# A change to a kernel

A Trainium2 kernel in Tile. Each change is traced through the code before it is run; then its result is given, and at the end why.

## The inputs

From the reference program:

~~~python
D_MODEL = 1024
BATCH = 1
SEQ = 1024
DEPTH = 2
N_MIXERS = 2
PLE_DIM = 256
CONV_DIM = D_MODEL
CONV_WIDTH = 31
HEAD_DIM = 64
HEADS_PER_GROUP = 8
DILATION_GROUPS = ((128, 1), (512, 4), (2048, 16))
N_GROUPS = len(DILATION_GROUPS)
QKV_DIM = N_GROUPS * HEADS_PER_GROUP * HEAD_DIM
ATTN_OUT_DIM = HEADS_PER_GROUP * HEAD_DIM
BLOCK = 128
ROPE_THETA = 500000.0
ROT_DIM = HEAD_DIM // 4
EPS = 1e-6
NEG_INF = -1e30
N_CONV_LAYERS = (DEPTH + 1) // 2
N_ATTN_LAYERS = DEPTH // 2
OUT_SCALE = (2.0 * DEPTH) ** -0.5
PLE_SCALE = 0.5
DEPTH_2 = 1
GRID_W = 64
NA_HEADS = 8
NA_HEAD_DIM = 64
NA_WIDTH = NA_HEADS * NA_HEAD_DIM
NA_ROWS = 8
NA_COLS = 16
RET_HEADS = 4
RET_QK_DIM = 64
RET_V_DIM = 2 * RET_QK_DIM
RET_QK_WIDTH = RET_HEADS * RET_QK_DIM
RET_V_WIDTH = RET_HEADS * RET_V_DIM
RET_CHUNK = 128
ROPE_BASE = 10000.0
MIX_WIDTH = NA_WIDTH + RET_V_WIDTH
IN_WIDTH = 3 * NA_WIDTH + 2 * RET_QK_WIDTH + 2 * RET_V_WIDTH
D_FF = 4 * D_MODEL
NEG = -1e30
F32 = jnp.float32
def setup_inputs(seed=0):
    out = dict(first_inputs(seed))
    for name, value in second_inputs(seed + 1).items():
        if name != "x":
            out[name + "_2"] = value
    return out
def setup_inputs(seed=0):
    import zlib
    import numpy as np
    out = dict(_drawn_inputs(seed))
    spreads = {}
    factors = {'norm_g': 8.0,
     'conv_dw_b': 6.37,
     'conv_ln_g': 8.0,
     'conv_ln_b': 8.0,
     'attn_q_norm': 8.0,
     'attn_k_norm': 8.0,
     'ple_norm_g': 64.0,
     'na_rpb_2': 200.0,
     'ret_norm_gain_2': 51.17,
     'norm_mix_2': 10.303,
     'norm_mlp_2': 51.744,
     'norm_final_2': 19.182}
    for name, (base, spread) in spreads.items():
        noise = np.random.default_rng([zlib.crc32(name.encode()), seed]).standard_normal(out[name].shape)
        drawn = base * np.exp(spread * noise) if base else spread * noise
        out[name] = __import__('jax').numpy.asarray(drawn.astype(out[name].dtype))
    for name, factor in factors.items():
        out[name] = (out[name] * factor).astype(out[name].dtype)
    return out
~~~

## The kernel

This version passes the check below. Parts that the changes do not touch are left out, as marked.

~~~python
import math
from contextlib import ExitStack
import numpy as np
import concourse.bass as bass
import concourse.tile as tile
from concourse import mybir
from concourse.masks import make_identity
F32 = mybir.dt.float32
FR = mybir.dt.float32r
BF = mybir.dt.bfloat16
I32 = mybir.dt.int32
AF = mybir.ActivationFunctionType
ALU = mybir.AluOpType
AX = mybir.AxisListType
PSUM = bass.MemoryType.PSUM
P = 128
S = 1024
D = 1024
KT = D // P
NT = S // P
EPS = 1e-6
NEG = -1e30
TAPS = 31
PAD = TAPS - 1
POOL_TAPS = 11
W_SIZE = 1024
W_PAIRS = 5
V_LG, V_LB, V_DB, N_VEC = range(4)
G_N0, G_P0, G_N1, G_P1, G_MIX, G_MLP, G_FIN = range(7)
class Kern:
    def __init__(self, tc, A):
        self.tc, self.nc, self.A = tc, tc.nc, A
        self.uid = 0
        self.dma_rr = 0
    def nm(self, s):
        self.uid += 1
        return f"{s}_{self.uid}"
    def pool(self, ctx, name, side=None, space=None, bufs=1):
        kw = dict(name=name, bufs=bufs, reuse_waits="tile")
        if side is not None:
            kw["side"] = side
        if space is not None:
            kw["space"] = space
        return ctx.enter_context(self.tc.tile_pool(**kw))
    def t(self, pool, shape, dt, tag, bufs=1):
        return pool.tile(shape, dt, tag=tag, name=self.nm(tag), bufs=bufs)
    def split(self, hi, lo, src, hi_eng="act", lo_eng="dve"):
        nc = self.nc
        if hi_eng == "act":
            nc.scalar.activation(hi, src, AF.Copy)
        elif hi_eng == "dve":
            nc.vector.tensor_copy(hi, src)
        else:
            nc.gpsimd.tensor_copy(hi, src)
        eng = nc.vector if lo_eng == "dve" else nc.gpsimd
        eng.tensor_tensor(out=lo, in0=src, in1=hi.bitcast(F32), op=ALU.subtract)
    def mm(self, *shape):
        return self.t(self.psm, list(shape) or [P, 512], F32, "mm", 2)
    def tr(self, *shape):
        return self.t(self.psm, list(shape) or [P, 4, P], F32, "tr", 2)
    def split_ps(self, hi, lo, src, scale=1.0):
        self.nc.scalar.activation(hi, src, AF.Copy, scale=scale)
        if scale == 1.0:
            self.nc.vector.tensor_tensor(out=lo, in0=src, in1=hi.bitcast(F32), op=ALU.subtract)
        else:
            self.nc.vector.scalar_tensor_tensor(out=lo, in0=src, scalar=scale, in1=hi.bitcast(F32),
                                                op0=ALU.mult, op1=ALU.subtract)
    def wpieces(self, src, kt, n, hi_eng="act", lo_eng="dve"):
        nc = self.nc
        per = W_SIZE // n
        got = []
        for k0 in range(0, kt, per):
            kk = min(per, kt - k0)
            st = self.t(self.wpool, [P, W_SIZE], F32, "ws", 2)
            nc.sync.dma_start(st[:, : kk * n], src[:, k0 * n : (k0 + kk) * n])
            pool, bufs = self.wpool, W_PAIRS
            if self.w_turn >= W_PAIRS:
                pool, bufs = self.wmore, self.n_more
            self.w_turn = (self.w_turn + 1) % (W_PAIRS + self.n_more)
            hi = self.t(pool, [P, W_SIZE], FR, "wh", bufs)
            lo = self.t(pool, [P, W_SIZE], FR, "wl", bufs)
            self.split(hi[:, : kk * n], lo[:, : kk * n], st[:, : kk * n], hi_eng, lo_eng)
            for k in range(kk):
                got.append((hi[:, k * n : (k + 1) * n], lo[:, k * n : (k + 1) * n]))
        return got
    def mm3(self, out, stat, mov, first, last):
        nc = self.nc
        (sh, sl), (mh, ml) = stat, mov
        nc.tensor.matmul(out, sh, mh, start=first, stop=False)
        nc.tensor.matmul(out, sh, ml, start=False, stop=False)
        nc.tensor.matmul(out, sl, mh, start=False, stop=last)
    def more_weights(self, ctx, n):
        self.n_more, self.w_turn = n, 0
        self.wmore = self.pool(ctx, self.nm("wmore"), side="left") if n else None
    def rstd(self, pool, ssq, n, width, tag="rstd"):
        nc = self.nc
        r = self.t(pool, [P, n], F32, tag, 4)
        nc.gpsimd.tensor_scalar(out=r, in0=ssq, scalar1=1.0 / width, scalar2=EPS, op0=ALU.mult, op1=ALU.add)
        nc.gpsimd.tensor_tensor(out=r, in0=r, in1=self.mhalf[:, :n], op=ALU.pow)
        return r
    def gain(self, pool, n, bufs=2):
        g = self.t(pool, [P, D], F32, "gain", bufs)
        self.nc.scalar.dma_start(g, self.A["gains"][n : n + 1, :].to_broadcast([P, D]))
        return g
    def normed(self, pool, x, gain, bufs=2):
        nc = self.nc
        junk = self.t(pool, [P, D], BF, "junk", 1)
        ssq = self.t(pool, [P, 1], F32, "ssq", 4)
        nc.scalar.activation(junk, x, AF.Square, accum_out=ssq)
        r = self.rstd(pool, ssq, 1, D, "rx")
        h = self.t(pool, [P, D], F32, "h", bufs)
        nc.vector.scalar_tensor_tensor(out=h, in0=x, scalar=r, in1=gain, op0=ALU.mult, op1=ALU.mult)
        return h
    def turn(self, h, hi, lo):
        nc = self.nc
        kt = h.shape[1] // P
        for k0 in range(0, kt, 4):
            kk = min(4, kt - k0)
            pt = self.tr()
            for k in range(kk):
                nc.tensor.transpose(pt[:, k, :], h[:, (k0 + k) * P : (k0 + k + 1) * P], self.ident)
            self.split_ps(hi(k0, kk), lo(k0, kk), pt[:, :kk, :])
    def full_dst(self, T, i):
        def g(k, kk):
            return T[:, k, i * P : (i + 1) * P] if kk == 1 else T[:, k : k + kk, i * P : (i + 1) * P]
        return g
    def tile_dst(self, T):
        def g(k, kk):
            return T[:, k, :] if kk == 1 else T[:, k : k + kk, :]
        return g
    def newH(self):
        return (self.t(self.hpool, [P, KT, S], FR, "Hh"), self.t(self.hpool, [P, KT, S], FR, "Hl"))
    def norm_into(self, pool, x, H, i, gain):
        h = self.normed(pool, x, gain)
        self.turn(h, self.full_dst(H[0], i), self.full_dst(H[1], i))
    def setup(self, ctx):
        nc, A = self.nc, self.A
        c = self.pool(ctx, "const", side="left")
        self.cpool = c
        self.ident = self.t(c, [P, P], F32, "ident")
        make_identity(nc, self.ident)
        self.vec = self.t(c, [P, N_VEC * 8], F32, "vec")
        nc.sync.dma_start(self.vec, A["vec"])
        self.wpool = self.pool(ctx, "w", side="left")
        self.hpool = self.pool(ctx, "H", side="right")
        self.psm = self.pool(ctx, "psm", space=PSUM)
        self.mhalf = self.t(c, [P, 16], F32, "mhalf")
        nc.gpsimd.memset(self.mhalf, -0.5)
def ple_proj(K, l, pp, pl):
    nc, A = K.nc, K.A
    w = [K.wpieces(A["ple_w_proj"][l, n], 2, 512) for n in range(2)]
    for i in range(NT):
        pi = K.t(pl, [P, 256], F32, "p", 2)
        nc.sync.dma_start(pi, A["p"][l, i * P : (i + 1) * P, :])
        ph = K.t(pl, [P, 2, P], FR, "ph", 2)
        pq = K.t(pl, [P, 2, P], FR, "pq", 2)
        K.turn(pi, K.tile_dst(ph), K.tile_dst(pq))
        for n in range(2):
            out = K.mm()
            for k in range(2):
                K.mm3(out, (ph[:, k, :], pq[:, k, :]), w[n][k], k == 0, k == 1)
            o = K.t(pl, [P, 512], F32, "sig", 3)
            nc.scalar.activation(o, out, AF.Copy)
            nc.sync.dma_start(pp[l][i * P : (i + 1) * P, n * 512 : (n + 1) * 512], o)
def layer0_segment(K, x_in, x1, x2, pp, zt, sg):
    with ExitStack() as ctx:
        K.more_weights(ctx, 3)
        pl = K.pool(ctx, "l0", side="right")
        ps = K.pool(ctx, "ps0", space=PSUM)
        conv_part(K, x_in, zt, sg, pp, pl, ps)
        return conv_out_part(K, x_in, zt, sg, pp, x1, x2, pl, ps)
def conv_part(K, x_in, zt, sg, pp, pl, ps):
    nc, A = K.nc, K.A
    H = K.newH()
    gn = K.gain(pl, G_N0)
    for i in range(NT):
        xi = K.t(pl, [P, D], F32, "x", 3)
        (nc.sync if i % 2 else nc.scalar).dma_start(xi, x_in[i * P : (i + 1) * P, :])
        K.norm_into(pl, xi, H, i, gn)
    dw = K.t(pl, [P, 8 * TAPS], F32, "dw")
    nc.scalar.dma_start(dw, A["dw"])
    def chan_gemm(w, n):
        out = K.mm()
        for k in range(KT):
            c = slice(n * 512, (n + 1) * 512)
            K.mm3(out, w[k], (H[0][:, k, c], H[1][:, k, c]), k == 0, k == KT - 1)
        return out
    ys = {}
    def ab(m):
        wb = K.wpieces(A["conv_w_in"][8 + m], KT, P)
        wa = K.wpieces(A["conv_w_in"][m], KT, P)
        y = K.t(pl, [P, PAD + S], F32, "y", 4)
        ys[m] = y
        nc.gpsimd.memset(y[:, :PAD], 0.0)
        for n in range(2):
            pb = chan_gemm(wb, n)
            sb = K.t(pl, [P, 512], F32, "sig", 3)
            nc.scalar.activation(sb, pb, AF.Sigmoid)
            pa = chan_gemm(wa, n)
            nc.vector.tensor_tensor(out=y[:, PAD + n * 512 : PAD + (n + 1) * 512], in0=pa, in1=sb, op=ALU.mult)
    def conv(m):
        y = ys.pop(m)
        acc = K.t(ps, [P, S], F32, "acc", 2)
        zp = K.t(pl, [P, S], F32, "pp", 2)
        nv = TAPS - POOL_TAPS
        for j in range(nv, TAPS):
            wj = dw[:, m * TAPS + j : m * TAPS + j + 1]
            if j == nv:
                nc.scalar.activation(zp, y[:, j : j + S], AF.Copy, scale=wj)
            else:
                tmp = K.t(pl, [P, S], F32, "x", 3)
                nc.scalar.activation(tmp, y[:, j : j + S], AF.Copy, scale=wj)
                nc.gpsimd.tensor_tensor(out=zp, in0=zp, in1=tmp, op=ALU.add)
        for j in range(nv):
            wj = dw[:, m * TAPS + j : m * TAPS + j + 1]
            if j == 0:
                nc.vector.tensor_scalar(out=acc, in0=y[:, j : j + S], scalar1=wj,
                                        scalar2=K.vec[:, V_DB * 8 + m : V_DB * 8 + m + 1],
                                        op0=ALU.mult, op1=ALU.add)
            else:
                nc.vector.scalar_tensor_tensor(out=acc, in0=y[:, j : j + S], scalar=wj, in1=acc,
                                               op0=ALU.mult, op1=ALU.add)
        nc.vector.tensor_tensor(out=zp, in0=acc, in1=zp, op=ALU.add)
        nc.sync.dma_start(zt[m], zp)
    def gate(m):
        w = K.wpieces(A["conv_w_in"][16 + m], KT, P)
        for n in range(2):
            pg = chan_gemm(w, n)
            g = K.t(pl, [P, 512], F32, "sig", 3)
            nc.scalar.activation(g, pg, AF.Silu)
            nc.sync.dma_start(sg[m][:, n * 512 : (n + 1) * 512], g)
    todo = [(ab, m) for m in range(8)] + [(gate, m) for m in range(8)] + [(lambda l: ple_proj(K, l, pp, pl), 0)]
    lead = {0: 3, 1: 4, 2: 5, 3: 7, 4: 9, 5: 11, 6: 13, 7: 16}
    n = 0
# ... lines 235 to 241 left out
class TokPhase:
    def __init__(self, K, w_src, kt, prep, done, pl, tags=("ah", "al")):
        self.K, self.w_src, self.kt, self.prep_f, self.done = K, w_src, kt, prep, done
        self.pl, self.tags = pl, tags
        self.act, self.w = {}, None
    def load(self):
        if self.w is None:
            self.w = [self.K.wpieces(self.w_src[n], self.kt, 512) for n in range(2)]
    def prep(self, i):
        K = self.K
        hi, lo = [K.t(self.pl, [P, self.kt, P], FR, t, 2 if self.tags[0] != self.tags[1] else 4) for t in self.tags]
        self.act[i] = (hi, lo, self.prep_f(i, hi, lo))
    def gemm(self, i):
        K = self.K
        self.load()
        hi, lo, more = self.act.pop(i)
        outs = []
        for n in range(2):
            out = K.mm()
            for k in range(self.kt):
                K.mm3(out, (hi[:, k, :], lo[:, k, :]), self.w[n][k], k == 0, k == self.kt - 1)
            outs.append(out)
        self.done(i, outs, more)
def run_tok(phases, ahead=2, fill=None):
    seq = [(p, i) for p in phases for i in range(NT)]
    for n in range(min(ahead, len(seq))):
        seq[n][0].prep(seq[n][1])
    if fill is not None:
        fill()
    for n, (p, i) in enumerate(seq):
        p.load()
        if n + ahead < len(seq):
            q, j = seq[n + ahead]
            q.prep(j)
        p.gemm(i)
def ple_phase(K, l, x1, x2, pp, gcol, pl, **kw):
    nc, A = K.nc, K.A
    gp, gn = K.gain(pl, G_P0 if l == 0 else G_P1), K.gain(pl, gcol)
    def prep(i, hi, lo):
        xi = K.t(pl, [P, D], F32, "x", 3)
        nc.sync.dma_start(xi, x1[i * P : (i + 1) * P, :])
        ppi = K.t(pl, [P, D], F32, "pp", 2)
        nc.sync.dma_start(ppi, pp[l][i * P : (i + 1) * P, :])
        h = K.normed(pl, xi, gp)
        K.turn(h, K.tile_dst(hi), K.tile_dst(lo))
        return xi, ppi
    def done(i, outs, more):
        xi, ppi = more
        for n, out in enumerate(outs):
            c = slice(n * 512, (n + 1) * 512)
            s = K.t(pl, [P, 512], F32, "sig", 3)
            nc.scalar.activation(s, out, AF.Sigmoid)
            nc.gpsimd.tensor_tensor(out=s, in0=s, in1=ppi[:, c], op=ALU.mult)
            nc.vector.tensor_tensor(out=xi[:, c], in0=xi[:, c], in1=s, op=ALU.add)
        nc.sync.dma_start(x2[i * P : (i + 1) * P, :], xi)
        if i == 0:
            ph.H = K.newH()
        K.norm_into(pl, xi, ph.H, i, gn)
    ph = TokPhase(K, A["ple_w_gate"][l], KT, prep, done, pl, **kw)
    return ph
def residual(K, i, outs, x_old, x_new, pl):
    nc = K.nc
    xi = K.t(pl, [P, D], F32, "x", 3)
    nc.sync.dma_start(xi, x_old[i * P : (i + 1) * P, :])
    for n, out in enumerate(outs):
        c = slice(n * 512, (n + 1) * 512)
        nc.vector.tensor_tensor(out=xi[:, c], in0=out, in1=xi[:, c], op=ALU.add)
    if x_new is not None:
        nc.sync.dma_start(x_new[i * P : (i + 1) * P, :], xi)
    return xi
def conv_out_part(K, x_in, zt, sg, pp, x1, x2, pl, ps):
    nc, A = K.nc, K.A
    def prep(i, hi, lo):
        z = K.t(pl, [P, KT, P], F32, "h", 2)
        g = K.t(pl, [P, KT, P], F32, "pp", 2)
        c = slice(i * P, (i + 1) * P)
        nc.sync.dma_start(z, zt.rearrange("m p t -> p m t")[:, :, c])
        nc.sync.dma_start(g, sg.rearrange("m p t -> p m t")[:, :, c])
        pt = K.t(ps, [P, KT, P], F32, "acc", 2)
        for m in range(KT):
            nc.tensor.transpose(pt[:, m, :], z[:, m, :], K.ident)
        st = K.t(pl, [P, 2, 6], F32, "st", 2)
        for n in range(2):
            nc.vector.bn_stats(st[:, n, :], pt[:, 4 * n : 4 * n + 4, :].rearrange("p a b -> p (a b)"))
        mv = K.t(pl, [P, 2], F32, "mv", 2)
        nc.vector.bn_aggr(mv, st.rearrange("p a b -> p (a b)"))
        r = K.rstd(pl, mv[:, 1:2], 1, 1.0, "rln")
        zn = K.t(pl, [P, KT, P], F32, "h", 2)
        nc.vector.tensor_scalar(out=zn, in0=pt, scalar1=mv[:, 0:1], scalar2=r,
                                op0=ALU.subtract, op1=ALU.mult)
        t = K.t(pl, [P, KT, P], F32, "x", 3)
        for k0 in range(0, KT, 4):
            pb = K.tr()
            for k in range(4):
                nc.tensor.transpose(pb[:, k, :], zn[:, k0 + k, :], K.ident)
            for k in range(4):
                m = k0 + k
                nc.scalar.activation(t[:, m, :], pb[:, k, :], AF.Silu,
                                     scale=K.vec[:, V_LG * 8 + m : V_LG * 8 + m + 1],
                                     bias=K.vec[:, V_LB * 8 + m : V_LB * 8 + m + 1])
        nc.vector.tensor_tensor(out=t, in0=t, in1=g, op=ALU.mult)
        K.split(hi, lo, t)
    def done(i, outs, more):
        residual(K, i, outs, x_in, x1, pl)
    def fill():
        ple_proj(K, 1, pp, pl)
    a = TokPhase(K, A["conv_w_out"], KT, prep, done, pl, tags=("y", "y"))
    b = ple_phase(K, 0, x1, x2, pp, G_N1, pl, tags=("y", "y"))
    run_tok([a, b], fill=fill)
    return b.H
DIL = (1, 4, 16)
ROT = 16
INV_FREQ = [float(v) for v in (np.float32(1.0) / np.power(np.float32(500000.0), np.arange(0, 16, 2, dtype=np.float32) / np.float32(16)))]
TWO_PI = 2.0 * math.pi
RND = 12582912.0
def two_pi_parts():
    a = np.float32(6.28125)
    b = np.float32(np.frombuffer((np.array([TWO_PI - float(a)], np.float32).view(np.uint32) & np.uint32(0xFFFFF000)).tobytes(), np.float32)[0])
    c = np.float32(TWO_PI - float(a) - float(b))
    return float(a), float(b), float(c)
def rope_tables(K, pl):
    nc, A = K.nc, K.A
    n = 24 * 8
    pi = K.t(pl, [P, 24], I32, "posi")
    nc.sync.dma_start(pi, A["pos"])
    pf = K.t(pl, [P, 24], F32, "posf")
    nc.vector.tensor_copy(pf, pi)
    ang = K.t(pl, [P, 8, 24], F32, "ang")
    for f in range(8):
        nc.vector.tensor_scalar(out=ang[:, f, :], in0=pf, scalar1=INV_FREQ[f], scalar2=None, op0=ALU.mult)
    trig = []
    pa, pb, pc = two_pi_parts()
    for which in range(2):
        shift = 0.25 if which == 0 else 0.0
        q = K.t(pl, [P, 8, 24], F32, "rq")
        r = K.t(pl, [P, 8, 24], F32, "trig", 2)
        nc.vector.tensor_scalar(out=q, in0=ang, scalar1=1.0 / TWO_PI, scalar2=shift, op0=ALU.mult, op1=ALU.add)
        nc.vector.tensor_scalar(out=q, in0=q, scalar1=RND, scalar2=None, op0=ALU.add)
        nc.vector.tensor_scalar(out=q, in0=q, scalar1=-RND, scalar2=None, op0=ALU.add)
        nc.vector.scalar_tensor_tensor(out=r, in0=q, scalar=-pa, in1=ang, op0=ALU.mult, op1=ALU.add)
        nc.vector.scalar_tensor_tensor(out=r, in0=q, scalar=-pb, in1=r, op0=ALU.mult, op1=ALU.add)
        nc.vector.scalar_tensor_tensor(out=r, in0=q, scalar=-pc, in1=r, op0=ALU.mult, op1=ALU.add)
        if which == 0:
            nc.vector.tensor_scalar(out=r, in0=r, scalar1=math.pi / 2, scalar2=None, op0=ALU.add)
        nc.vector.tensor_scalar(out=r, in0=r, scalar1=3.1415925, scalar2=-3.1415925, op0=ALU.min, op1=ALU.max)
        nc.scalar.activation(r, r, AF.Sin)
        trig.append(r)
    cos, sin = trig
    gn = K.t(pl, [P, 2, 64], F32, "qkg")
    nc.sync.dma_start(gn, A["qk_gain"])
    TC = K.t(pl, [P, 24, 2, 16], F32, "TC")
    TS = K.t(pl, [P, 24, 2, 16], F32, "TS")
    bc = lambda ap: ap.unsqueeze(1).to_broadcast([P, 24, 8])
    for w in range(2):
        c3 = cos.rearrange("p f n -> p n f")
        s3 = sin.rearrange("p f n -> p n f")
        nc.vector.tensor_tensor(out=TC[:, :, w, 0:8], in0=c3, in1=bc(gn[:, w, 0:8]), op=ALU.mult)
        nc.vector.tensor_tensor(out=TC[:, :, w, 8:16], in0=c3, in1=bc(gn[:, w, 8:16]), op=ALU.mult)
        nc.vector.tensor_tensor(out=TS[:, :, w, 8:16], in0=s3, in1=bc(gn[:, w, 0:8]), op=ALU.mult)
        nc.vector.scalar_tensor_tensor(out=TS[:, :, w, 0:8], in0=s3, scalar=-1.0, in1=bc(gn[:, w, 8:16]),
                                       op0=ALU.mult, op1=ALU.mult)
    return gn, TC, TS
def attn_segment(K, H, y_dram):
    nc, tc, A = K.nc, K.tc, K.A
    passes = [(0, 0), (2, 0), (1, 0), (1, 1), (2, 1), (0, 1)]
    last = {0: 1, 1: 0}
    gdram = {p: tc.dram_tile([S, 264], F32, name=f"go{p[0]}{p[1]}") for p in passes if last[p[1]] != p[0]}
    with ExitStack() as ctx:
        K.more_weights(ctx, 3)
        pl = K.pool(ctx, "attn", side="right")
        ps = K.pool(ctx, "ps2", space=PSUM)
        mask01 = K.t(pl, [P, 384], F32, "mask01")
        nc.sync.dma_start(mask01, A["mask01"])
        mask2 = K.t(pl, [P, P], F32, "mask2")
        nc.sync.dma_start(mask2, A["mask2"])
        masks = [mask01, mask01, mask2]
        gn, TC, TS = rope_tables(K, pl)
        KRh = K.t(pl, [P, 2, 4, P], FR, "KRh")
        KRl = K.t(pl, [P, 2, 4, P], FR, "KRl")
        def tokens(g, s):
            if g == 2:
                return slice(s, S, 8)
            if g == 1:
                return slice(s // 2 + 512 * (s % 2), 512 * (s % 2 + 1), 4)
            return slice(s * P, (s + 1) * P)
        def stat(g, s):
            return lambda k: (H[0][:, k, tokens(g, s)], H[1][:, k, tokens(g, s)])
        def stage_a(c, g, hh, s, w):
            st = stat(g, s)
            slot = c["n"] % 4
            qk = K.mm()
            for k in range(KT):
                K.mm3(qk, st(k), w[0][k], k == 0, k == KT - 1)
            vv = K.mm(P, 4, 64)
            for k in range(KT):
                K.mm3(vv, st(k), w[1][k], k == 0, k == KT - 1)
            sq = K.t(pl, [P, 512], F32, "sq", 2)
            nc.scalar.activation(sq, qk, AF.Square)
            ssq = K.t(pl, [P, 8], F32, "ssq8", 3)
            nc.vector.tensor_reduce(out=ssq, in_=sq.rearrange("p (h d) -> p h d", h=8), op=ALU.add, axis=AX.X)
            r = K.rstd(pl, ssq, 8, 64, "r8")
            qn = K.t(pl, [P, 2, 4, 64], F32, "qn", 2)
            nc.vector.tensor_tensor(out=qn.rearrange("p g h d -> p (g h) d"), in0=qk.rearrange("p (h d) -> p h d", h=8),
                                    in1=r.unsqueeze(2).to_broadcast([P, 8, 64]), op=ALU.mult)
            V = K.t(pl, [P, 4, P], FR, "V", 4)
            nc.scalar.activation(V[:, :, 0:64], vv, AF.Copy)
            nc.vector.tensor_tensor(out=V[:, :, 64:128], in0=vv, in1=V[:, :, 0:64].bitcast(F32), op=ALU.subtract)
            i = g * 8 + s
            tb = lambda T, a, b: T[:, i, :, a:b].unsqueeze(2).to_broadcast([P, 2, 4, b - a])
            t2 = K.t(pl, [P, 2, 4, 16], F32, "rot", 2)
            nc.gpsimd.tensor_tensor(out=t2[:, :, :, 0:8], in0=qn[:, :, :, 8:16], in1=tb(TS, 0, 8), op=ALU.mult)
            nc.gpsimd.tensor_tensor(out=t2[:, :, :, 8:16], in0=qn[:, :, :, 0:8], in1=tb(TS, 8, 16), op=ALU.mult)
            nc.gpsimd.tensor_tensor(out=qn[:, :, :, 0:16], in0=qn[:, :, :, 0:16], in1=tb(TC, 0, 16), op=ALU.mult)
            nc.gpsimd.tensor_tensor(out=qn[:, :, :, 0:16], in0=qn[:, :, :, 0:16], in1=t2, op=ALU.add)
            nc.gpsimd.tensor_tensor(out=qn[:, :, :, 16:64], in0=qn[:, :, :, 16:64],
                                    in1=gn[:, :, 16:64].unsqueeze(2).to_broadcast([P, 2, 4, 48]), op=ALU.mult)
            pt = K.tr()
            qf = qn.rearrange("p g h d -> p (g h d)")
            for j in range(4):
                nc.tensor.transpose(pt[:, j, :], qf[:, j * P : (j + 1) * P], K.ident)
# ... lines 462 to 466 left out
        def stage_b(c, g, hh, s, cur, prev):
            slot = cur["slot"]
            if prev is None:
                nb, vs = 1, [cur["V"]]
                mk = masks[g][:, 128:256] if g < 2 else masks[g]
                kk = lambda T, a, pr: T[64 * a : 64 * a + 64, pr, slot, :]
            elif slot > 0:
                nb, vs = 2, [prev["V"], cur["V"]]
                mk = masks[g][:, 0:256]
                kk = lambda T, a, pr: T[64 * a : 64 * a + 64, pr, slot - 1 : slot + 1, :]
            else:
                nb, vs = 2, [cur["V"], prev["V"]]
                mk = masks[g][:, 128:384]
                kk = lambda T, a, pr: T[64 * a : 64 * a + 64, pr, 0:4:3, :]
            nk = nb * P
            if g == last[hh]:
                G = K.t(pl, [P, 3, 264], F32, "G0", 2)
                for n, o in enumerate(o for o in range(3) if o != g):
                    nc.sync.dma_start(G[:, 1 + n, :], gdram[o, hh][tokens(g, s), :])
                go = G[:, 0, :]
            else:
                go = K.t(pl, [P, 264], F32, "G", 2)
            o_ps = K.t(ps, [P, 4, P], F32, "o", 1)
            for pr in range(2):
                pe = K.t(pl, [P, 2, 256], F32, "pe", 3)
                sps = [K.t(ps, [P, 256], F32, "s", 2) for _ in range(2)]
                for a in range(2):
                    qh, ql = cur["Q"][0][64 * a : 64 * a + 64, pr, :], cur["Q"][1][64 * a : 64 * a + 64, pr, :]
                    K.mm3(sps[a][:, :nk], (qh, ql), (kk(KRh, a, pr), kk(KRl, a, pr)), True, True)
                for a in range(2):
                    h = 2 * pr + a
                    nc.vector.tensor_tensor_reduce(out=pe[:, a, :nk], in0=sps[a][:, :nk], in1=mk, scale=-0.125, scalar=3e38,
                                                   op0=ALU.add, op1=ALU.min, accum_out=go[:, 256 + h : 257 + h])
                    nc.scalar.activation(pe[:, a, :nk], pe[:, a, :nk], AF.Exp, scale=-1.0,
                                         bias=go[:, 256 + h : 257 + h], accum_out=go[:, 260 + h : 261 + h])
                pt = K.t(ps, [P, 2, 2, P], F32, "pt", 1)
                for a in range(2):
                    for b in range(nb):
                        nc.tensor.transpose(pt[:, a, b, :], pe[:, a, b * P : (b + 1) * P], K.ident)
                Th = K.t(pl, [P, 2, 2, P], FR, "Th", 2)
                Tl = K.t(pl, [P, 2, 2, P], FR, "Tl", 2)
                K.split_ps(Th[:, :, :nb, :], Tl[:, :, :nb, :], pt[:, :, :nb, :])
                for a in range(2):
                    h = 2 * pr + a
                    for b in range(nb):
                        nc.tensor.matmul(o_ps[:, h, :], Th[:, a, b, :], vs[b][:, h, :], start=b == 0, stop=False)
                        nc.tensor.matmul(o_ps[:, h, 0:64], Tl[:, a, b, :], vs[b][:, h, 0:64], start=False, stop=b == nb - 1)
            tmp = K.t(pl, [P, 4, 64], F32, "otmp", 2)
            nc.scalar.activation(tmp, o_ps[:, :, 64:128], AF.Copy)
            nc.vector.tensor_tensor(out=go[:, 0:256].rearrange("p (h d) -> p h d", h=4), in0=o_ps[:, :, 0:64], in1=tmp, op=ALU.add)
            if g == last[hh]:
                combine(g, hh, s, G)
            else:
                nc.sync.dma_start(gdram[g, hh][tokens(g, s), :], go)
        def combine(g, hh, s, G):
# ... lines 522 to 538 left out
            nc.vector.tensor_tensor(out=y, in0=y, in1=G[:, 2, 0:256], op=ALU.add)
            nc.sync.dma_start(y_dram[tokens(g, s), hh * 256 : (hh + 1) * 256], y)
        c = {"n": 0}
        steps = [(g, hh, s) for g, hh in passes for s in range(NT)]
        ws = {}
        def weights(g, hh):
            if (g, hh) not in ws:
                ws.clear()
                a = A["attn_w_qkv"][g * 2 + hh]
                ws[(g, hh)] = K.wpieces(a[:, : KT * 512], KT, 512), K.wpieces(a[:, KT * 512 :], KT, 256)
            return ws[(g, hh)]
        def run_a(n):
            g, hh, s = steps[n]
            r = stage_a(c, g, hh, s, weights(g, hh))
            c["n"] += 1
            return r
        done = {0: run_a(0)}
        for n, (g, hh, s) in enumerate(steps):
            if n + 1 < len(steps):
                done[n + 1] = run_a(n + 1)
            has_prev = (g == 0 and s > 0) or (g == 1 and s % 2 == 1)
            stage_b(c, g, hh, s, done[n], done[n - 1] if has_prev else None)
            done.pop(n - 1, None)
def attn_out_segment(K, H, y_dram, pp, x2, x3, x4):
    nc, A = K.nc, K.A
    with ExitStack() as ctx:
        K.more_weights(ctx, 3)
        pl = K.pool(ctx, "tok1", side="right")
        wg = K.wpieces(A["attn_w_gate"], KT, 512)
        def prep(i, hi, lo):
            y = K.t(pl, [P, 512], F32, "h", 2)
            t = slice(i * P, (i + 1) * P)
            nc.sync.dma_start(y, y_dram[t, :])
            out = K.mm()
            for k in range(KT):
                K.mm3(out, (H[0][:, k, t], H[1][:, k, t]), wg[k], k == 0, k == KT - 1)
            g = K.t(pl, [P, 512], F32, "sig", 3)
            nc.scalar.activation(g, out, AF.Silu)
            nc.vector.tensor_tensor(out=y, in0=y, in1=g, op=ALU.mult)
            K.turn(y, K.tile_dst(hi), K.tile_dst(lo))
        def done(i, outs, more):
            residual(K, i, outs, x2, x3, pl)
        a = TokPhase(K, A["attn_w_out"], 4, prep, done, pl)
        b = ple_phase(K, 1, x3, x4, pp, G_MIX, pl)
        run_tok([a, b])
        return b.H
NA_BAND = (0, 8, 24, 32)
def decay_tables(K, pl):
    nc, A = K.nc, K.A
    z = K.t(pl, [P, 8], F32, "z")
    nc.sync.dma_start(z, A["decay"])
    cv = K.t(pl, [P, 4], F32, "cvec")
    nc.sync.dma_start(cv, A["ret_idx"])
    diff = K.t(pl, [P, 2, P], F32, "raw", 2)
    nc.sync.dma_start(diff, A["ret_diff"])
    e = K.t(pl, [P, 8], F32, "dec_e")
# ... lines 595 to 618 left out
    DT = K.t(pl, [P, 4, P], F32, "DT")
# ... lines 620 to 624 left out
    nc.vector.tensor_scalar(out=DT, in0=DT, scalar1=0.125, scalar2=None, op0=ALU.mult)
    xi = K.t(pl, [P, 4, 2], F32, "xi")
    ze = K.t(pl, [P, 4, 2], F32, "ze")
    cd = K.t(pl, [P, 4], F32, "cd")
    for d in range(2):
        l = lg[:, 4 * d : 4 * d + 4]
        nc.vector.tensor_scalar(out=xi[:, :, d], in0=l, scalar1=cv[:, d : d + 1], scalar2=None, op0=ALU.mult)
        nc.vector.tensor_scalar(out=ze[:, :, d], in0=l, scalar1=cv[:, 2 + d : 3 + d], scalar2=None, op0=ALU.mult)
        nc.vector.tensor_scalar(out=cd[64 * d : 64 * d + 64, :], in0=lg[64 * d : 64 * d + 64, 4 * d : 4 * d + 4],
                                scalar1=128.0, scalar2=None, op0=ALU.mult)
    nc.scalar.activation(xi, xi, AF.Exp)
    nc.scalar.activation(ze, ze, AF.Exp)
    nc.vector.tensor_scalar(out=ze, in0=ze, scalar1=0.125, scalar2=None, op0=ALU.mult)
    nc.scalar.activation(cd, cd, AF.Exp)
    return DT, xi, ze, cd
def mix_segment(K, H, mix, sgd):
    nc, tc, A = K.nc, K.tc, K.A
    nvd = tc.dram_tile([S, 8, P], FR, name="nvd")
    nqd = tc.dram_tile([4, 2, 2, P, S], FR, name="nqd")
    with ExitStack() as ctx:
        K.more_weights(ctx, 0)
        ev = K.pool(ctx, "ev", side="left")
        ps = K.pool(ctx, "ps4", space=PSUM)
        w = {}
        def tok_gemm(name, i):
            if name not in w:
                w[name] = K.wpieces(A[name], KT, 512)
            out = K.mm()
            t = slice(i * P, (i + 1) * P)
            for k in range(KT):
                K.mm3(out, (H[0][:, k, t], H[1][:, k, t]), w[name][k], k == 0, k == KT - 1)
            return out
        def nv(i):
            out = tok_gemm("w_in2_nv", i).rearrange("p (h d) -> p h d", h=8)
            v = K.t(ev, [P, 8, 2, 64], FR, "ev", 2)
            K.split_ps(v[:, :, 0, :], v[:, :, 1, :], out)
            nc.gpsimd.dma_start(nvd[i * P : (i + 1) * P], v.rearrange("p h x d -> p h (x d)"))
        def nqk(pr, which, n):
# ... lines 663 to 670 left out
            if which == 0:
                v = lambda x: e[:, x, :].rearrange("p (b r c) -> p b r c", b=4, r=8)
                K.split_ps(v(0), v(1), out.rearrange("p (r b c) -> p b r c", r=8, b=4))
            else:
                K.split_ps(e[:, 0, :], e[:, 1, :], out, 0.125)
            nc.gpsimd.dma_start(nqd[pr, which].rearrange("x p t -> p x t")[:, :, c], e)
        def rgate(half, i):
            name = f"rg{half}"
            if name not in w:
                w[name] = K.wpieces(A["w_in2_rg"][half], KT, 256)
            out = K.mm(P, 256)
            t, c = slice(i * P, (i + 1) * P), slice(half * 256, (half + 1) * 256)
            for k in range(KT):
                K.mm3(out, (H[0][:, k, t], H[1][:, k, t]), w[name][k], k == 0, k == KT - 1)
            g = K.t(ev, [P, 256], F32, "ev", 2)
            nc.scalar.activation(g, out, AF.Copy)
            nc.sync.dma_start(sgd[t, c], g)
# ... lines 688 to 690 left out
        def fill(n):
            for _ in range(min(n, len(todo))):
                f, a = todo.pop(0)
                f(*a)
# ... lines 695 to 705 left out
    nc, tc, A = K.nc, K.tc, K.A
    DT, xi, ze, cd = decay_tables(K, pl)
# ... lines 708 to 758 left out
    def zeros():
        z = K.t(pl, [P, 4, P], F32, "raw", 2)
        nc.gpsimd.memset(z, 0.0)
        return z
# ... lines 763 to 784 left out
        sh = K.t(pl, [P, 4, P], FR, "rsh", 2)
# ... lines 786 to 814 left out
def neighbourhood(K, mix, nvd, nqd, plan, pl, ps):
    nc, tc, A = K.nc, K.tc, K.A
    mixv = mix.rearrange("(r c) f -> r c f", c=64)
    vv = nvd.rearrange("(b r c) h e -> r c b (h e)", b=4, r=4)
    def load(pr):
# ... lines 820 to 825 left out
        VB = K.t(pl, [P, 4, 4, 2 * P], FR, "VB", 2)
# ... lines 827 to 882 left out
def mix_out_segment(K, mix, sgd, x4, x5):
    nc, A = K.nc, K.A
    with ExitStack() as ctx:
        K.more_weights(ctx, 3)
        pl = K.pool(ctx, "tok2", side="right")
        gm = K.gain(pl, G_MLP, 1)
        rgain = K.t(pl, [P, 512], F32, "rgain")
        nc.sync.dma_start(rgain, A["ret_gain"])
        H = K.newH()
        def prep(i, hi, lo):
            y = K.t(pl, [P, D], F32, "y", 2)
            nc.sync.dma_start(y, mix[i * P : (i + 1) * P, :])
            g = K.t(pl, [P, 512], F32, "gs", 2)
            nc.sync.dma_start(g, sgd[i * P : (i + 1) * P, :])
            nc.gpsimd.tensor_tensor(out=y[:, 512:1024], in0=y[:, 512:1024], in1=rgain, op=ALU.mult)
            nc.scalar.activation(g, g, AF.Silu)
            nc.vector.tensor_tensor(out=y[:, 512:1024], in0=y[:, 512:1024], in1=g, op=ALU.mult)
            K.turn(y, K.tile_dst(hi), K.tile_dst(lo))
        def done(i, outs, more):
            xi = residual(K, i, outs, x4, x5, pl)
            K.norm_into(pl, xi, H, i, gm)
        run_tok([TokPhase(K, A["w_out2"], KT, prep, done, pl)])
    return H
def mlp_segment(K, x5, H, out):
    nc, tc, A = K.nc, K.tc, K.A
    with ExitStack() as ctx:
        K.more_weights(ctx, 1)
        pl = K.pool(ctx, "mlp", side="right")
        ps = K.pool(ctx, "ps6", space=PSUM)
        xs = []
        for i in range(NT):
            xi = K.t(pl, [P, D], F32, "xres", NT)
            nc.sync.dma_start(xi, x5[i * P : (i + 1) * P, :])
            xs.append(xi)
        gf = K.gain(pl, G_FIN, 1)
        NF = 4096 // P
        def up(f):
# ... lines 920 to 932 left out
        def down(us, f0):
            ws = [K.wpieces(A["w_down"][f0 + j], 1, D)[0] for j in range(len(us))]
            for i in range(NT):
                for n in range(2):
                    c = slice(n * 512, (n + 1) * 512)
                    o = K.t(ps, [P, 512], F32, "acc", 4)
                    for j, (uh, ul) in enumerate(us):
                        t = slice(i * P, (i + 1) * P)
                        K.mm3(o, (uh[:, t], ul[:, t]), (ws[j][0][:, c], ws[j][1][:, c]), j == 0, j == len(us) - 1)
                    nc.vector.tensor_tensor(out=xs[i][:, c], in0=o, in1=xs[i][:, c], op=ALU.add)
        us = [up(0), up(1)]
        for f in range(0, NF, 2):
            nxt = [up(f + 2), up(f + 3)] if f + 2 < NF else None
            down(us, f)
            us = nxt
        for i in range(NT):
            junk = K.t(pl, [P, D], BF, "junk", 1)
            ssq = K.t(pl, [P, 1], F32, "ssq", 4)
            nc.scalar.activation(junk, xs[i], AF.Square, accum_out=ssq)
            r = K.rstd(pl, ssq, 1, D, "rx")
            nc.vector.scalar_tensor_tensor(out=xs[i], in0=xs[i], scalar=r, in1=gf, op0=ALU.mult, op1=ALU.mult)
            nc.sync.dma_start(out[i * P : (i + 1) * P, :], xs[i])
def dump(K, src, out):
    with ExitStack() as c2:
        pl = K.pool(c2, "dump", side="right")
        for i in range(NT):
            o = K.t(pl, [P, D], F32, "o", 2)
            K.nc.sync.dma_start(o[:, :src.shape[1]], src[i * P : (i + 1) * P, :])
            K.nc.sync.dma_start(out[i * P : (i + 1) * P, :src.shape[1]], o[:, :src.shape[1]])
def first_norm(K, x, gcol):
    H = K.newH()
    with ExitStack() as c:
        pl = K.pool(c, "norm", side="right")
        gcol = K.gain(pl, gcol)
        for i in range(NT):
            xi = K.t(pl, [P, D], F32, "x", 2)
            K.nc.scalar.dma_start(xi, x[i * P : (i + 1) * P, :])
            K.norm_into(pl, xi, H, i, gcol)
    return H
def program(tc, A, out, upto=99, start=0):
    K = Kern(tc, A)
    def dram(name, shape):
        return tc.dram_tile(shape, F32, name=name)
    with ExitStack() as ctx:
        K.setup(ctx)
        x0 = A["x"]
        pp = [dram(f"pp{l}", [S, D]) for l in range(2)]
        x1, x2, x3, x4 = [dram(f"x{j}", [S, D]) for j in range(1, 5)]
        y = dram("y", [S, 512])
        if start == 0:
            zt, sg = dram("zt", [KT, P, S]), dram("sg", [KT, P, S])
            H1 = layer0_segment(K, x0, x1, x2, pp, zt, sg)
            if upto == 0:
                return dump(K, x2, out)
        if start == 1:
            H1 = first_norm(K, x0, G_N1)
        if start <= 1:
            attn_segment(K, H1, y)
            if upto == 1:
                return dump(K, y, out)
            H2 = attn_out_segment(K, H1, y, pp, x2, x3, x4)
        if start == 2:
            H2 = first_norm(K, x0, G_MIX)
            x4 = x0
        mix, sgd = dram("mix", [S, D]), dram("sgd", [S, 512])
        if start <= 2:
            mix_segment(K, H2, mix, sgd)
            if upto == 2:
                return dump(K, mix, out)
            x5 = dram("x5", [S, D])
            H3 = mix_out_segment(K, mix, sgd, x4, x5)
        else:
            H3 = first_norm(K, x0, G_MLP)
            x5 = x0
        mlp_segment(K, x5, H3, out)
def chunked(w, n):
    k, m = w.shape
    return np.ascontiguousarray(
        w.reshape(k // P, P, m // n, n).transpose(2, 1, 0, 3).reshape(m // n, P, (k // P) * n))
def cols(v):
    return np.asarray(v).reshape(8, P).T
def token_order(g, s):
    p = np.arange(P)
    if g == 0:
        return P * s + p
    if g == 1:
        return s // 2 + 4 * (P * (s % 2) + p)
    return s + 8 * p
def host(inp):
# ... lines 1022 to 1039 left out
    a["attn_w_gate"] = chunked(w[:, 4608:], 512)[0]
    a["attn_w_out"] = chunked(inp["attn_w_out"][0], 512)
    a["qk_gain"] = np.ascontiguousarray(np.broadcast_to(
        np.stack([inp["attn_q_norm"][0], inp["attn_k_norm"][0]])[None], (P, 2, 64)))
# ... lines 1044 to 1067 left out
    inv = (1.0 / (10000.0 ** (np.arange(0, 64, 2, dtype=np.float32) / np.float32(64)))).astype(np.float32)
    ang = np.arange(S, dtype=np.float32)[:, None] * inv[None]
    trig = np.stack([np.cos(ang), np.sin(ang)]).astype(np.float32)
    a["ret_trig"] = np.ascontiguousarray(trig.reshape(2, NT, P, 32).transpose(2, 0, 1, 3))
    rpb = np.pad(inp["na_rpb_2"][0], ((0, 0), (0, 1), (0, 1)), constant_values=NEG)
    qr, qc = np.arange(P) // 16, np.arange(P) % 16
    kr, kc = np.arange(384) // 32, np.arange(384) % 32
    tiles = []
# ... lines 1076 to 1087 left out
def kernel(**inputs):
    import concourse.bacc as bacc
    from concourse.bass_utils import run_bass_kernel_spmd
    arrays = {"in_" + k: v for k, v in host(inputs).items()}
    nc = bacc.Bacc("TRN2", target_bir_lowering=False, num_devices=1)
    A = {n[3:]: nc.dram_tensor(n, a.shape, mybir.dt.from_np(a.dtype), kind="ExternalInput").ap()
         for n, a in arrays.items()}
    out = nc.dram_tensor("out", (S, D), F32, kind="ExternalOutput").ap()
    with tile.TileContext(nc, schedule_with_timeline_sim=True) as tc:
        program(tc, A, out)
    r = run_bass_kernel_spmd(nc, [arrays], core_ids=[0])
    return r.results[0]["out"].reshape(1, S, D)
~~~

## The check

Each version is built for the chip and then run in the instruction-level simulator with its race detector on. The run must end, and the outputs must be finite and agree with the reference within bounds. A version can fail by a data race, a semaphore race, a deadlock, NaN or inf, wrong values, a read of memory that it has not written, or a refusal by the build. The simulator fills memory that was never written with NaN and refuses most reads of bytes that still belong to an earlier tile. Tile gives a tile its slot at its first write; tiles of one tag take their slots in the order in which the code first writes them, while other ready work may be reordered; a deadlock over slots is found when the kernel is built.

## Change 1, to the kernel above

~~~diff
--- before.py
+++ after.py
@@ -102,9 +102,9 @@
         g = self.t(pool, [P, D], F32, "gain", bufs)
         self.nc.scalar.dma_start(g, self.A["gains"][n : n + 1, :].to_broadcast([P, D]))
         return g
-    def normed(self, pool, x, gain, bufs=2):
+    def normed(self, pool, x, gain, junk=None, bufs=2):
         nc = self.nc
-        junk = self.t(pool, [P, D], BF, "junk", 1)
+        junk = self.t(*(junk or (pool, [P, D], BF, "junk", 1)))
         ssq = self.t(pool, [P, 1], F32, "ssq", 4)
         nc.scalar.activation(junk, x, AF.Square, accum_out=ssq)
         r = self.rstd(pool, ssq, 1, D, "rx")
@@ -130,8 +130,8 @@
         return g
     def newH(self):
         return (self.t(self.hpool, [P, KT, S], FR, "Hh"), self.t(self.hpool, [P, KT, S], FR, "Hl"))
-    def norm_into(self, pool, x, H, i, gain):
-        h = self.normed(pool, x, gain)
+    def norm_into(self, pool, x, H, i, gain, junk=None):
+        h = self.normed(pool, x, gain, junk)
         self.turn(h, self.full_dst(H[0], i), self.full_dst(H[1], i))
     def setup(self, ctx):
         nc, A = self.nc, self.A
@@ -274,34 +274,35 @@
             q, j = seq[n + ahead]
             q.prep(j)
         p.gemm(i)
-def ple_phase(K, l, x1, x2, pp, gcol, pl, **kw):
+def ple_phase(K, l, x1, x2, pp, gcol, pl, sh=None, **kw):
     nc, A = K.nc, K.A
     gp, gn = K.gain(pl, G_P0 if l == 0 else G_P1), K.gain(pl, gcol)
+    junk = (sh, [P, D], BF, "h", 2) if sh else None
     def prep(i, hi, lo):
         xi = K.t(pl, [P, D], F32, "x", 3)
         nc.sync.dma_start(xi, x1[i * P : (i + 1) * P, :])
-        ppi = K.t(pl, [P, D], F32, "pp", 2)
+        ppi = K.t(sh, [P, D], F32, "x", 2) if sh else K.t(pl, [P, D], F32, "pp", 2)
         nc.sync.dma_start(ppi, pp[l][i * P : (i + 1) * P, :])
-        h = K.normed(pl, xi, gp)
+        h = K.normed(pl, xi, gp, junk)
         K.turn(h, K.tile_dst(hi), K.tile_dst(lo))
         return xi, ppi
     def done(i, outs, more):
         xi, ppi = more
         for n, out in enumerate(outs):
             c = slice(n * 512, (n + 1) * 512)
-            s = K.t(pl, [P, 512], F32, "sig", 3)
+            s = K.t(sh or pl, [P, 512], F32, "sig", 3)
             nc.scalar.activation(s, out, AF.Sigmoid)
             nc.gpsimd.tensor_tensor(out=s, in0=s, in1=ppi[:, c], op=ALU.mult)
             nc.vector.tensor_tensor(out=xi[:, c], in0=xi[:, c], in1=s, op=ALU.add)
         nc.sync.dma_start(x2[i * P : (i + 1) * P, :], xi)
         if i == 0:
             ph.H = K.newH()
-        K.norm_into(pl, xi, ph.H, i, gn)
+        K.norm_into(pl, xi, ph.H, i, gn, junk)
     ph = TokPhase(K, A["ple_w_gate"][l], KT, prep, done, pl, **kw)
     return ph
-def residual(K, i, outs, x_old, x_new, pl):
+def residual(K, i, outs, x_old, x_new, pl, bufs=3):
     nc = K.nc
-    xi = K.t(pl, [P, D], F32, "x", 3)
+    xi = K.t(pl, [P, D], F32, "x", bufs)
     nc.sync.dma_start(xi, x_old[i * P : (i + 1) * P, :])
     for n, out in enumerate(outs):
         c = slice(n * 512, (n + 1) * 512)
@@ -359,21 +360,21 @@
     b = np.float32(np.frombuffer((np.array([TWO_PI - float(a)], np.float32).view(np.uint32) & np.uint32(0xFFFFF000)).tobytes(), np.float32)[0])
     c = np.float32(TWO_PI - float(a) - float(b))
     return float(a), float(b), float(c)
-def rope_tables(K, pl):
+def rope_tables(K, pl, sh):
     nc, A = K.nc, K.A
     n = 24 * 8
     pi = K.t(pl, [P, 24], I32, "posi")
     nc.sync.dma_start(pi, A["pos"])
     pf = K.t(pl, [P, 24], F32, "posf")
     nc.vector.tensor_copy(pf, pi)
-    ang = K.t(pl, [P, 8, 24], F32, "ang")
+    ang = K.t(sh, [P, 8, 24], F32, "sig", 3)
     for f in range(8):
         nc.vector.tensor_scalar(out=ang[:, f, :], in0=pf, scalar1=INV_FREQ[f], scalar2=None, op0=ALU.mult)
     trig = []
     pa, pb, pc = two_pi_parts()
     for which in range(2):
         shift = 0.25 if which == 0 else 0.0
-        q = K.t(pl, [P, 8, 24], F32, "rq")
+        q = K.t(sh, [P, 8, 24], F32, "h", 2)
         r = K.t(pl, [P, 8, 24], F32, "trig", 2)
         nc.vector.tensor_scalar(out=q, in0=ang, scalar1=1.0 / TWO_PI, scalar2=shift, op0=ALU.mult, op1=ALU.add)
         nc.vector.tensor_scalar(out=q, in0=q, scalar1=RND, scalar2=None, op0=ALU.add)
@@ -401,7 +402,7 @@
         nc.vector.scalar_tensor_tensor(out=TS[:, :, w, 0:8], in0=s3, scalar=-1.0, in1=bc(gn[:, w, 8:16]),
                                        op0=ALU.mult, op1=ALU.mult)
     return gn, TC, TS
-def attn_segment(K, H, y_dram):
+def attn_segment(K, H, y_dram, sh):
     nc, tc, A = K.nc, K.tc, K.A
     passes = [(0, 0), (2, 0), (1, 0), (1, 1), (2, 1), (0, 1)]
     last = {0: 1, 1: 0}
@@ -415,7 +416,7 @@
         mask2 = K.t(pl, [P, P], F32, "mask2")
         nc.sync.dma_start(mask2, A["mask2"])
         masks = [mask01, mask01, mask2]
-        gn, TC, TS = rope_tables(K, pl)
+        gn, TC, TS = rope_tables(K, pl, sh)
         KRh = K.t(pl, [P, 2, 4, P], FR, "KRh")
         KRl = K.t(pl, [P, 2, 4, P], FR, "KRl")
         def tokens(g, s):
@@ -435,12 +436,12 @@
             vv = K.mm(P, 4, 64)
             for k in range(KT):
                 K.mm3(vv, st(k), w[1][k], k == 0, k == KT - 1)
-            sq = K.t(pl, [P, 512], F32, "sq", 2)
+            sq = K.t(sh, [P, 512], F32, "sig", 3)
             nc.scalar.activation(sq, qk, AF.Square)
             ssq = K.t(pl, [P, 8], F32, "ssq8", 3)
             nc.vector.tensor_reduce(out=ssq, in_=sq.rearrange("p (h d) -> p h d", h=8), op=ALU.add, axis=AX.X)
             r = K.rstd(pl, ssq, 8, 64, "r8")
-            qn = K.t(pl, [P, 2, 4, 64], F32, "qn", 2)
+            qn = K.t(sh, [P, 2, 4, 64], F32, "h", 2)
             nc.vector.tensor_tensor(out=qn.rearrange("p g h d -> p (g h) d"), in0=qk.rearrange("p (h d) -> p h d", h=8),
                                     in1=r.unsqueeze(2).to_broadcast([P, 8, 64]), op=ALU.mult)
             V = K.t(pl, [P, 4, P], FR, "V", 4)
@@ -480,7 +481,7 @@
                 kk = lambda T, a, pr: T[64 * a : 64 * a + 64, pr, 0:4:3, :]
             nk = nb * P
             if g == last[hh]:
-                G = K.t(pl, [P, 3, 264], F32, "G0", 2)
+                G = K.t(sh, [P, D], F32, "x", 2)[:, : 3 * 264].rearrange("p (n d) -> p n d", n=3)
                 for n, o in enumerate(o for o in range(3) if o != g):
                     nc.sync.dma_start(G[:, 1 + n, :], gdram[o, hh][tokens(g, s), :])
                 go = G[:, 0, :]
@@ -503,8 +504,8 @@
                 for a in range(2):
                     for b in range(nb):
                         nc.tensor.transpose(pt[:, a, b, :], pe[:, a, b * P : (b + 1) * P], K.ident)
-                Th = K.t(pl, [P, 2, 2, P], FR, "Th", 2)
-                Tl = K.t(pl, [P, 2, 2, P], FR, "Tl", 2)
+                Th = K.t(sh, [P, 2, 2, P], FR, "ah", 2)
+                Tl = K.t(sh, [P, 2, 2, P], FR, "al", 2)
                 K.split_ps(Th[:, :, :nb, :], Tl[:, :, :nb, :], pt[:, :, :nb, :])
                 for a in range(2):
                     h = 2 * pr + a
@@ -559,27 +560,27 @@
             has_prev = (g == 0 and s > 0) or (g == 1 and s % 2 == 1)
             stage_b(c, g, hh, s, done[n], done[n - 1] if has_prev else None)
             done.pop(n - 1, None)
-def attn_out_segment(K, H, y_dram, pp, x2, x3, x4):
+def attn_out_segment(K, H, y_dram, pp, x2, x3, x4, sh):
     nc, A = K.nc, K.A
     with ExitStack() as ctx:
         K.more_weights(ctx, 3)
         pl = K.pool(ctx, "tok1", side="right")
         wg = K.wpieces(A["attn_w_gate"], KT, 512)
         def prep(i, hi, lo):
-            y = K.t(pl, [P, 512], F32, "h", 2)
+            y = K.t(sh, [P, 512], F32, "h", 2)
             t = slice(i * P, (i + 1) * P)
             nc.sync.dma_start(y, y_dram[t, :])
             out = K.mm()
             for k in range(KT):
                 K.mm3(out, (H[0][:, k, t], H[1][:, k, t]), wg[k], k == 0, k == KT - 1)
-            g = K.t(pl, [P, 512], F32, "sig", 3)
+            g = K.t(sh, [P, 512], F32, "sig", 3)
             nc.scalar.activation(g, out, AF.Silu)
             nc.vector.tensor_tensor(out=y, in0=y, in1=g, op=ALU.mult)
             K.turn(y, K.tile_dst(hi), K.tile_dst(lo))
         def done(i, outs, more):
             residual(K, i, outs, x2, x3, pl)
-        a = TokPhase(K, A["attn_w_out"], 4, prep, done, pl)
-        b = ple_phase(K, 1, x3, x4, pp, G_MIX, pl)
+        a = TokPhase(K, A["attn_w_out"], 4, prep, done, sh)
+        b = ple_phase(K, 1, x3, x4, pp, G_MIX, pl, sh)
         run_tok([a, b])
         return b.H
 NA_BAND = (0, 8, 24, 32)
@@ -987,10 +988,12 @@
         if start == 1:
             H1 = first_norm(K, x0, G_N1)
         if start <= 1:
-            attn_segment(K, H1, y)
-            if upto == 1:
-                return dump(K, y, out)
-            H2 = attn_out_segment(K, H1, y, pp, x2, x3, x4)
+            with ExitStack() as c2:
+                sh = K.pool(c2, "both", side="right")
+                attn_segment(K, H1, y, sh)
+                if upto == 1:
+                    return dump(K, y, out)
+                H2 = attn_out_segment(K, H1, y, pp, x2, x3, x4, sh)
         if start == 2:
             H2 = first_norm(K, x0, G_MIX)
             x4 = x0
~~~

### Trace

1. The diff, hunk by hunk.
- `normed`, `norm_into`: an optional `junk` tuple picks the pool, tag and bufs of the Square output. `bufs` moves to fifth place.
- `ple_phase`: with `sh`, junk goes to `sh` "h" (BF [P,1024], 2 slots), `ppi` to `sh` "x" (2), `s` to `sh` "sig" (3).
- `residual`: new `bufs=3`, which no caller passes.
- `rope_tables`: `ang` to `sh` "sig", `q` to `sh` "h".
- `stage_a`: `sq` to "sig", `qn` to "h".
- `stage_b`: `G` becomes a view of an `sh` "x" [P,1024] tile, and `Th`, `Tl` go to "ah", "al".
- `attn_out_segment`: `y` to "h", `g` to "sig". Phase `a` takes hi/lo from `sh`, phase `b` from `pl`.
- `program`: pool "both" spans both segments.
No PSUM tile or explicit semaphore is touched.

2. Calls and operands. `normed` is called as `(pool, x, gain, junk)` and `(pl, xi, gp, junk)`, and no printed caller passes `bufs` by position. Layer 0 passes no `sh`, so it keeps its old tiles. The tests `if sh` and `sh or pl` take the truth value of a pool object. The same engines access the same dtypes, all in SBUF. Within `sh` the bufs agree per tag: "h" 2, "x" 2, "sig" 3, "ah" and "al" 2. For phase `a` the default tags differ, so `prep` asks for 2.

3. SBUF per partition, with the attention segment first.
- Constant: H 64 KiB, "ws" 8, five wh/wl pairs 40, `wmore` 24, const about 1. Total 137 KiB.
- `sh`: "sig" 3×2 = 6, "h" 2×2 = 4 (qn, y and bf16 junk are each 2048 B), "x" 2×4 = 8, "ah" 4, "al" 4 (Th and the [P,4,P] hi are 2048 B). Total 26 KiB.
- Removed from "attn": ang 0.75, rq 0.75, sq 4, qn 4, G0 2×3168 B ≈ 6.2, Th and Tl 8. Total 23.7 KiB, so the net growth is about 2.3 KiB.
- Left in "attn": masks 2, trig 1.5, gn 0.5, TC and TS 6, KRh and KRl 8, V 8, rot 1, G 2.1, pe 6, otmp 2, small tiles under 1. About 38 KiB.
- Lines 462–466 (Q tiles) and 522–538 (combine) are left out, so their tiles are not counted.
The printed tiles reach about 201 KiB of roughly 208 usable. The full total cannot be formed, so this segment stays an open risk.

4. Space in the output segment. "tok1" now holds gain 8, x 12, h 8, ah and al of phase `b` 16, and small tiles, about 44.5 KiB. It previously also held sig 6, pp 8 and junk 2, about 60.5 KiB. The new total is 137 + 26 + 44.5 ≈ 207.5 KiB, which needs a byte count.
- H 65536, ws 8192, wh/wl 40960, wmore 24576: 139264.
- `sh` 26624, giving 165888.
- "tok1" large tiles 8192 + 12288 + 8192 + 16384 = 45056, giving 210944.
- const: ident 512, `vec` [P, 3·8] 96, mhalf 64, about 700 with padding.
- ssq and rx: 8 slots of 32 to 128 B, so 256 to 1024.
The sum is about 211900 to 212700, against about 212,800. It fits by about 100 to 900 B. The Trainium skill, "SBUF — State Buffer", gives the usable size only as about 208 KiB, so a refusal for space remains possible. The moves of junk, `ppi` and `s` save 16 KiB, and the sum fits only because of them.

5. Slots in `rope_tables`. `ang` is read in both `which` trips, and the first `sq` takes another of the 3 "sig" slots. The two `q` tiles use both "h" slots and die at `scalar=-pc`, on VectorE before the `qn` write of `run_a(0)`. Nothing in rope depends on `qn`, so there is no cycle.

6. Attention loop. `sq` dies at `tensor_reduce` and `qn` at the four transposes, each with at least as many slots as before. `Th` and `Tl` keep 2 slots and are written and read over `[:nb]` only. The view of `G` covers 792 of 1024 columns. Rows 1 and 2 are filled by DMA over 264 columns. Row 0 gets columns 256–259 and 260–263 from the two `accum_out` writes and 0–255 from the final add. The printed reads, such as `G[:, 2, 0:256]`, stay within written columns. The rest of `combine` is left out.

7. Phase `a` in `run_tok`, with ahead=2. prep(0) and prep(1) fill both hi/lo slots. At n=0, prep(2) is traced before gemm(0), and its `split_ps` needs the slot that gemm(0) frees. Can gemm(0) be blocked behind it? The "mm" tag has 2 slots. The `out` of prep(2) is freed by its Silu, which needs only a "sig" slot. The outs of gemm(0) then proceed. prep(2) holds one "tr" slot, and gemm(0) with `residual` needs none. `y`(2) needs an "h" slot freed by the transposes of `y`(0). The first hi of phase `a` follows the last `Th`, released at the end of attention. At n=5, prep a(7) waits on gemm a(5) in the same way.

8. Crossing into phase `b`. At n=6, prep b(0) gets hi/lo from `pl`, so it no longer waits on gemm a(6). Its junk follows `y`(7) in "h". That slot frees when `y`(6) is transposed. junk(b0) also needs `x3` block 0, written at done a(0). `y`(7) is first written by a DMA that needs only the release of `y`(5). Its transposes need a "tr" slot, taken in code order before those of b(0). Each junk has no reader and is released right after its write. `ppi`(0) follows the last `G` in "x". All these waits point backward in code order.

9. Phase `b` in steady state. At n=8, prep b(2) is traced before gemm b(0).
- `ppi`(2) needs the slot of `ppi`(0), freed in done(0). Its DMA has no consumer in prep, so it only waits, with 2 slots as "pp" had.
- `xi`(2) takes the third "x" slot of `pl`.
- At n=9, `xi`(3) waits for done b(0), which is traced earlier.
- junk order is prep(i+2), then done(i). junk of prep(i+2) needs `xi`(i+2), freed by done(i−1), so done(i) is not stuck behind a cycle.
- `s` has 3 slots for 2 tiles per done.
- The hi of b(i+2) waits on gemm b(i). prep holds both "tr" slots meanwhile, but those matmuls need only "mm", freed by the sigmoids of done(i−1).
The last trips, b(6) and b(7), have no preps ahead of them and drain.

10. Arithmetic is unchanged, since every hunk moves storage only.

11. Weighing. No slot cycle, unwritten read or illegal operand shows in the printed lines. The riskiest new access is junk sharing "h" with `y` across the phase boundary. It is closed by `K.turn(y, ...)` releasing `y` with no dependence on phase `b`. The open risk is SBUF space, within about 1 KiB in the output segment and partly unseen in attention, which would be a build refusal. The count fits, so the forecast is a pass.

Verdict before the run: it passes the check (chance of passing: 62 in 100).

### Result

The version passed the check.

## Why change 1 passed

A near version deadlocked:

~~~text
DeadlockException: Deadlock detected!
Tile x_2411_12545 (needed by I-12546, InstDMACopy from kernel.py::283) is waiting for a slot of tag 'x' of pool 'tok1' (bufs=3); all of that tag's slots are held by x_2339_12268, x_2352_12327, x_2389_12434.
Tile ah_2387_12432 (needed by I-12451, InstActivation from kernel.py::62) is waiting for a slot of tag 'ah' of pool 'tok1' (bufs=2); all of that tag's slots are held by ah_2337_12266, ah_2350_12325.
Tile x_2362_12379 (needed by I-12380, InstDMACopy from kernel.py::306) is waiting for a slot of tag 'x' of pool 'both' (bufs=2); all of that tag's slots are held by x_2340_12270, x_2353_12329.
[cut]
~~~

From that version to this one:

~~~diff
--- before.py
+++ after.py
@@ -579,5 +579,5 @@
             K.turn(y, K.tile_dst(hi), K.tile_dst(lo))
         def done(i, outs, more):
-            residual(K, i, outs, x2, x3, sh, 2)
+            residual(K, i, outs, x2, x3, pl)
         a = TokPhase(K, A["attn_w_out"], 4, prep, done, sh)
         b = ple_phase(K, 1, x3, x4, pp, G_MIX, pl, sh)
~~~

The tightest place is the crossing from phase `a` to phase `b` in `run_tok`. With `ahead=2`, prep b(0) and prep b(1) are traced before gemm a(6) and gemm a(7). Their `xi` and `ppi` tiles live until done b(0) and done b(1). The rule comes from the code's bufs counts and the check's statement that tiles of one tag are first written in code order: tiles held across the lookahead must leave a slot for the tile that frees them.

The near version's `residual(K, i, outs, x2, x3, sh, 2)` put the residual tile into "x" of `both`, 2 slots, shared with `ppi`. By the name counter, x_2340_12270 and x_2353_12329 are `ppi`(0) and `ppi`(1), each named right after its `xi` (x_2339, x_2352), and x_2362_12379 is the residual tile of a(7): junk, `ssq`, `r`, `h`, two "tr" tiles and two "mm" tiles take the eight numbers after 2353. That tile gets no slot, so both outs of gemm a(7) keep the 2 "mm" slots. gemm b(0) cannot start, and done b(0) never releases `ppi`(0). The waits of ah_2387_12432 and x_2411_12545 follow from the same stall.

`residual(K, i, outs, x2, x3, pl)` keeps the tile in "x" of `tok1`, 3 slots. `xi` of b(0) and b(1) hold two, and the residual tile of a(7) takes the third once that of a(6) is stored. "x" of `both` then holds only `G` and `ppi`. A run on the chip: not run.

The trace in hindsight. One claim of step 9 fails at i = 0: the "mm" slots for gemm b(0) are freed by the adds in `residual` of a(7), not by sigmoids, and the third "x" slot that `xi`(2) takes is held by that residual tile until it is stored. Steps 7 to 9 carried the pass, and the byte sums of step 4 recount correctly (210944 before small tiles, against about 212,800).

The closest risk went uncounted. Step 8 did not set the residual tiles of a(6) and a(7) against `xi` of b(0) and b(1) in the 3 "x" slots, nor note that gemm b(0) gets "mm" only from the adds in `residual`. Step 11 named junk sharing "h" with `y` as the riskiest access instead.

The result settles the space doubts of steps 3 and 4 and the pool truth test that step 2 left open. Steps 3 and 6 rested partly on left-out lines of `stage_a` and `combine`.

To carry over. When a change moves tiles onto shared pool tags in a loop that preps ahead, count per tag, at each phase boundary, the tiles held by lookahead preps plus the tile that the current `done` still needs, and compare that with bufs.
